# A change to a kernel

A Trainium2 kernel in raw Bass. Each change is traced through the code before it is run; then its result is given, and at the end why.

## The inputs

From the reference program:

~~~python
D_MODEL = 1024
BATCH = 1
SEQ = 256
DEPTH = 2
D_FF = 2816
EPS = 1e-6
FOURIER_GROUPS = 8
FOURIER_GROUP_DIM = 128
FOURIER_WIDTH = FOURIER_GROUPS * FOURIER_GROUP_DIM
DIL_PAIRS = ((128, 1), (512, 4), (2048, 16))
DIL_HEADS_PER_GROUP = 2
DIL_HEAD_DIM = 64
DIL_HEADS = DIL_HEADS_PER_GROUP * len(DIL_PAIRS)
DIL_WIDTH = DIL_HEADS * DIL_HEAD_DIM
DIL_OUT_WIDTH = DIL_HEADS_PER_GROUP * DIL_HEAD_DIM
DIFF_HEADS = 4
DIFF_HEAD_DIM = 64
DIFF_QK_WIDTH = DIFF_HEADS * 2 * DIFF_HEAD_DIM
DIFF_V_DIM = 2 * DIFF_HEAD_DIM
DIFF_V_WIDTH = DIFF_HEADS * DIFF_V_DIM
SUBLN_EPS = 1e-5
Q_BLOCK = 128
IN_WIDTH = FOURIER_WIDTH + 3 * DIL_WIDTH + 2 * DIFF_QK_WIDTH + DIFF_V_WIDTH
N_BRANCHES = 3
NUM_BUCKETS = 32
MAX_DISTANCE = 1024
N_BIAS_HEADS = DIL_HEADS + DIFF_HEADS
NEG_INF = -1e30
DEPTH_2 = 1
MOBA_HEADS = 8
MOBA_HEAD_DIM = 128
MOBA_WIDTH = MOBA_HEADS * MOBA_HEAD_DIM
MOBA_BLOCK = 256
MOBA_TOPK = 3
MOBA_QCHUNK = 32
ROPE_DIM = MOBA_HEAD_DIM // 4
ROPE_THETA = 500000.0
def setup_inputs(seed=0):
    out = dict(first_inputs(seed))
    for name, value in second_inputs(seed + 1).items():
        if name != "x":
            out[name + "_2"] = value
    return out
def setup_inputs(seed=0):
    import zlib
    import numpy as np
    out = dict(_drawn_inputs(seed))
    spreads = {}
    factors = {}
    for name, (base, spread) in spreads.items():
        noise = np.random.default_rng([zlib.crc32(name.encode()), seed]).standard_normal(out[name].shape)
        drawn = base * np.exp(spread * noise) if base else spread * noise
        out[name] = jnp.asarray(drawn.astype(out[name].dtype))
    for name, factor in factors.items():
        out[name] = (out[name] * factor).astype(out[name].dtype)
    return out
~~~

## The kernel

This version passes the check below. Parts that the changes do not touch are left out, as marked.

~~~python
import math
from contextlib import ExitStack
import concourse.bass as bass
from concourse import mybir
import numpy as np
F32 = mybir.dt.float32
U32 = mybir.dt.uint32
I32 = mybir.dt.int32
F32R = mybir.dt.float32r
ALU = mybir.AluOpType
ACT = mybir.ActivationFunctionType
AX = mybir.AxisListType
P = 128
TOK = 256
TT = TOK // P
D = 1024
# ... lines 17 to 22 left out
TILE = TILE_UNITS * UNIT
RING = 4
BUFS = 4
EPS1, EPS2, SUBLN_EPS = 1e-6, 1e-5, 1e-5
NEG = -1e30
DIL_PAIRS = ((128, 1), (512, 4), (2048, 16))
DIL_GROUPS, DIL_SLOTS, DH = 3, 2, 64
DIFF_HEADS = 4
BIAS_HEADS = DIL_GROUPS * DIL_SLOTS + DIFF_HEADS
BUCKETS, MAX_DISTANCE = 32, 1024
QK_CHUNKS = 2 * DIL_GROUPS + 2 * DIFF_HEADS
UNITS = DIL_SLOTS * TT + DIFF_HEADS * TT
DIL_UNITS = DIL_SLOTS * TT
# ... lines 36 to 39 left out
MERGE_BLOCKS = 3 * DC + DC + 1 + DIFF_HEADS
# ... lines 41 to 44 left out
GLA_HEADS, GLA_DV = 4, 256
# ... lines 46 to 48 left out
LEVELS = (64, 32, 16, 8, 4, 2, 1)
EXPERTS, TOPK = 32, 4
MOE_RING = DC
EXPERT_TILES = EXPERTS * DC + 4
EXTRA = 4
PAIRS = DC // 2
CAP = 64
PASSES = TOK // CAP
LAYER_STEPS, MOE_STEPS = 50, 2 * PAIRS + 1
ALPHA, LIMIT = 1.702, 7.0
FFN1, QK0, V10, V20, G0, OUT0, FFN2 = 0, 66, 80, 88, 96, 133, 141
LU = 207
ADA_COLS = 3
STARTS = (0, 75, 152)
MQK0, GQK0, LOW0, GR0, GV0, SG0, SOUT0 = 8, 24, 32, 33, 41, 49, 81
SU = 89
ST = 32
# ... lines 66 to 82 left out
K_ID, K_ONES, K_EPS, KONST = 0, 128, 384, 392
# ... lines 84 to 91 left out
AT_BIAS, AT_RING, AT_UNITS, AT_HS, AT_REST = 4384, 9504, 21792, 29984, 34080
SBUF_BASE, SBUF_FLOATS = 16512, 53208
def build(nc, stream, experts, x_in, konst_in, cpad_in, layer_in, lam_in, cols_in, relb_in, onehot_in, konst1_in,
          konst2_in, bias_rows, out):
    with ExitStack() as ctx:
# ... lines 97 to 101 left out
        def sem(name):
            return ctx.enter_context(nc.semaphore(name))
        x = sb("x", AT_X, [P, DC, TOK])
        small = sb("small", AT_SMALL, [P, 64])
# ... lines 106 to 114 left out
        bias = sb("bias", AT_BIAS, [P, BIAS_HEADS, TT, TOK])
# ... lines 116 to 121 left out
        sq = rest("sq", 0, DC, TOK)
        std = rest("std", 2048, 4 * TOK)
# ... lines 124 to 137 left out
        vc = rest("vc", 7680, TT, 512)
# ... lines 139 to 141 left out
        C_MAX, C_SUM, C_REC = (8, 10, 28), (12, 14, 30), (24, 26, 59)
        PT = rest("PT", 13824, 2, 768)
        oc = rest("oc", 15360, DIFF_HEADS, TOK)
        ocs = rest("ocs", 16384, DIFF_HEADS, 2, TOK, dt=F32R)
# ... lines 146 to 220 left out
                     rest("extra_out2", 2 * DC * P, D), rest("extra_out3", 12832, D)]
        std_tok = small[:, 32:34]
        rtok2 = small[:, 34:36]
        ysum = small[:, 40:42]
# ... lines 225 to 230 stand in the diff
        ones_tok = konst[:, K_ONES:K_ONES + TOK]
        eps_col = {EPS1: konst[:, K_EPS:K_EPS + 1], EPS2: konst[:, K_EPS + 1:K_EPS + 2]}
        one_col = konst[:, K_EPS + 2:K_EPS + 3]
        eps_both = konst[:, K_EPS + 3:K_EPS + 4]
# ... lines 235 to 237 left out
        before = konst2[:, K2_BEFORE:K2_BEFORE + P]
# ... lines 239 to 279 left out
        proj_ready, proj_taken = sem("proj_ready"), sem("proj_taken")
        logits_ready, scores_made, max_ready = sem("logits_ready"), sem("scores_made"), sem("max_ready")
        exp_ready, probs_ready = sem("exp_ready"), sem("probs_ready")
        pt_ready, pt_taken = sem("pt_ready"), sem("pt_taken")
        ob_ready, ob_hi, ob_taken = sem("ob_ready"), sem("ob_hi"), sem("ob_taken")
# ... lines 285 to 291 stand in the diff
        four_hi, four_ready = sem("four_hi"), sem("four_ready")
        gates_ready, sig_ready, ys_ready = sem("gates_ready"), sem("sig_ready"), sem("ys_ready")
        merged_made, merged_hi, merged_ready = sem("merged_made"), sem("merged_hi"), sem("merged_ready")
        out_ready = sem("out_ready")
        rot_ready, roped = sem("rot_ready"), sem("roped")
# ... lines 297 to 339 left out
        IN_PART, OUT_PART = slice(0, 2 * DC * P), slice(2 * DC * P, TILE)
# ... lines 341 to 361 left out
        def _(sp):
# ... lines 363 to 393 left out
            def first_expert_tile(j):
                part = IN_PART if j < 4 else slice(0, TILE)
                sp.dma_start(slot(j)[:, part], experts[j][:, part]).then_inc(moe_landed[j], 16)
# ... lines 397 to 415 left out
            def expert_pass(p):
                for j in range(4):
                    sp.wait_ge(hid_ready, p * (EXPERTS * PAIRS) + j // 2 + 1)
# ... lines 419 to 422 left out
                def rest_of_tiles(e, part):
# ... lines 424 to 426 left out
                    for j in range(4):
                        sp.wait_ge(moe_used, p * (EXPERTS * DC) + e * DC + (j - 3))
                        sp.dma_start(slot(4 + j)[:, part], experts[e * DC + (DC + j)][:, part]).then_inc(moe_landed[4 + j], 16)
# ... lines 430 to 451 left out
        def _(pool):
# ... lines 453 to 455 left out
            for g in range(4):
                heads = slice(2 * g, 2 * g + 2) if g < DIL_GROUPS else slice(2 * g, BIAS_HEADS)
                pool.wait_ge(vec_taken, g + 1)
                n = heads.stop - heads.start
                pool.dma_start(bias_rows[heads], vecs[heads, g, :].unsqueeze(1).to_broadcast([n, P, VEC])).then_inc(rows_written, 16)
            pool.wait_ge(rows_written, 4 * 16)
            for qt in range(TT):
                skew = bass.AP(bias_rows.tensor, (TOK - 1) - qt * P,
                               [[VEC - 1, P], [P * VEC, BIAS_HEADS], [1, TOK]])
                pool.dma_start(bias[:, :, qt, :], skew).then_inc(bias_landed, 16)
# ... lines 466 to 483 left out
        def _(a):
            def round_unit(l, k, g=0):
# ... lines 486 to 490 left out
                nc.scalar.activation(u_hi[buffer_of(l, k)][:, :], raw_unit(l, k), ACT.Copy).then_inc(unit_hi, 1)
            def next_unit(l, k):
                if k < LU:
                    round_unit(l, k)
                else:
                    assert place_of(l + 1, k - LU)[1] > 0
                    a.wait_ge(unit_started, l * LU + (k + 2))
                    nc.scalar.activation(u_hi[layer_buffer(k - LU)][:, :], raw_unit(l + 1, k - LU), ACT.Copy).then_inc(unit_hi, 1)
            def squares(q, sq=sq):
                for b in range(OUTS):
                    a.wait_ge(x_ready, q * OUTS + (b + 1))
                    nc.scalar.activation(sq[:, 2 * b:2 * b + 2, :], x[:, 2 * b:2 * b + 2, :], ACT.Square).then_inc(sq_ready, 1)
            def round_x(q, gain):
                for b in range(OUTS):
# ... lines 505 to 508 left out
                    nc.scalar.activation(sq[:, 2 * b:2 * b + 2, :], x[:, 2 * b:2 * b + 2, :], ACT.Square).then_inc(sq_ready, 1)
            def root(q, eps, bank=SSUM):
                a.wait_ge(ssum_ready, q + 1)
                nc.scalar.activation(std[:, 0:TOK], ps[:, bank, 0:TOK], ACT.Sqrt, bias=eps_col[eps],
                                     scale=1.0 / D).then_inc(std_ready, 1)
            def ffn(l, f):
                k0 = (FFN1, FFN2)[f]
                def move_gate(i, g=0):
                    a.wait_ge(gate_ready, f_count(l, f, i, g))
                    nc.scalar.activation(gu[:, (i - 1) % 4, 0, :], ps[:, 2 * (i % 2), TOK:2 * TOK], ACT.Copy).then_inc(gate_moved, 1)
                def move_up(i, g=0):
                    a.wait_ge(up_ready, f_count(l, f, i, g))
                    nc.scalar.activation(gu[:, (i - 1) % 4, 1, :], ps[:, 2 * (i % 2) + 1, TOK:2 * TOK], ACT.Copy).then_inc(up_moved, 1)
# ... lines 522 to 537 left out
                if l == 0 and f == 0:
                    nc.scalar.activation(both_weight[:, :], both_weight[:, :], ACT.Sqrt)
# ... lines 540 to 560 left out
            nc.scalar.activation(small[:, 36:37], one_col, ACT.Copy)
            def first_hi(b):
                a.wait_ge(x_ready, b + 1)
                for c in (2 * b, 2 * b + 1):
                    op = nc.scalar.activation(hs[:, c, 0, :], x[:, c, :], ACT.Copy, scale=lp_all[:, 0, LP_FFN1 + c:LP_FFN1 + c + 1])
                op.then_inc(h_hi, 1)
            def first_unit(k):
                a.wait_ge(tile_landed[0], 16)
                nc.scalar.activation(u_hi[k][:, :], ring[:, 0, k * UNIT:(k + 1) * UNIT], ACT.Copy).then_inc(unit_hi, 1)
            def take_vec(g):
                a.wait_ge(vec_ready, g + 1)
                nc.scalar.activation(vecs[0:BIAS_HEADS, g, :], ps[0:BIAS_HEADS, VEC_BANKS[g], :], ACT.Copy).then_inc(vec_taken, 1)
# ... lines 573 to 584 left out
            for l in range(LAYERS):
                ffn(l, 0)
                round_x(l * 3 + 1, LP_MIX)
                def take_proj(r):
# ... lines 589 to 591 left out
                    if r < 2:
                        nc.scalar.activation(vc[:, t, :], ps[:, 4 + t, :], ACT.Copy, scale=f).then_inc(proj_taken, 1)
                    elif r < 4:
                        nc.scalar.activation(vb[:, t, :], ps[:, 6 + t, 0:384], ACT.Copy, scale=f)
                        nc.scalar.activation(a_tok[:, t, 0:P], ps[:, 6 + t, 384:512], ACT.Copy, scale=f).then_inc(proj_taken, 1)
                    else:
                        n = 512 - half * P
                        nc.scalar.activation(a_tok[:, t, P + half * 512:P + half * 512 + n], ps[:, SECOND_VALUES[2 * half + t], 0:n],
                                             ACT.Copy, scale=f).then_inc(proj_taken, 1)
# ... lines 601 to 604 left out
                def exps(u):
                    a.wait_ge(max_ready, l * UNITS + u + 1)
                    cm, cs, su = C_MAX[u % 3], C_SUM[u % 3], S[u % 3]
                    if u < DIL_UNITS:
                        nc.scalar.activation(su[:, :], su[:, :], ACT.Exp, bias=small[:, cm:cm + 1], accum_out=small[:, cs:cs + 1]).then_inc(exp_ready, 1)
                    else:
                        for m in range(2):
                            half = su[:, m * TOK:(m + 1) * TOK]
                            e = nc.scalar.activation(half, half, ACT.Exp, bias=small[:, cm + m:cm + m + 1], accum_out=small[:, cs + m:cs + m + 1])
                        e.then_inc(exp_ready, 1)
                def take_pt(u):
                    a.wait_ge(pt_ready, l * UNITS + u + 1)
                    n = 768 if u < DIL_UNITS else 256
                    nc.scalar.activation(PT[:, u % 2, 0:n], ps[:, 4:6, :].rearrange("p a b -> p (a b)")[:, 0:n],
                                         ACT.Copy).then_inc(pt_taken, 1)
                for c in range(DC - 1):
                    round_unit(l, V10 + c + 3)
                    if c == 0:
                        a.wait_ge(lamdot_ready, l + 1)
                        nc.scalar.activation(small[:, 2:4], small[:, 0:2], ACT.Exp).then_inc(lamexp_ready, 1)
# ... lines 625 to 634 left out
                for u in range(UNITS + 1):
# ... lines 636 to 645 left out
                    if w == DIL_UNITS - 1:
                        a.wait_ge(ob_ready, l + 1)
                        nc.scalar.activation(obs[:, 0, :], ps[:, 6, 0:TOK], ACT.Copy).then_inc(ob_hi, 1)
                    if w >= DIL_UNITS and w % 2 == 1:
                        hh = (w - DIL_UNITS) // 2
                        a.wait_ge(oc_ready, l * DIFF_HEADS + hh + 1)
                        nc.scalar.activation(oc[:, hh, :], ps[:, 6, 0:TOK], ACT.Copy).then_inc(oc_taken, 1)
                a.wait_ge(oc_taken, l * DIFF_HEADS + DIFF_HEADS)
                nc.scalar.activation(sq[:, 0:4, :], oc[:, :, :], ACT.Square).then_inc(osq_ready, 1)
                for r in range(6, PROJ):
                    take_proj(r)
                def take_sines(j):
                    a.wait_ge(dft2_ready, l * (FOURIER_GROUPS // 2) + j + 1)
                    pq = ps[:, 2 + j % 2, :].rearrange("p (a b) -> p a b", b=TOK)
                    nc.scalar.activation(fsin[:, j % 2, :, 0:P - 1], pq[:, :, COSINES:TOK], ACT.Copy).then_inc(sines_taken, 1)
                def round_four(j):
                    a.wait_ge(four_made, l * (FOURIER_GROUPS // 2) + j + 1)
                    nc.scalar.activation(fours[:, 2 * j:2 * j + 2, 0, :], fraw[:, j % 2, :, :], ACT.Copy).then_inc(four_hi, 1)
# ... lines 664 to 673 stand in the diff
                            round_four((g - 5) // 2)
# ... lines 675 to 682 stand in the diff
                for m in range(DC):
                    for j in range(-(-37 * m // DC), -(-(37 * m + 24) // DC)):
                        round_unit(l, G0 + j + 3)
                    if m > 0:
                        round_merged(m - 1)
                    a.wait_ge(gates_scaled, l * DC + m + 1)
                    for j in range(3):
                        c = LP_BGATE + j * DC + m
                        e = nc.scalar.activation(sg[:, m % 2, j, :], sg[:, m % 2, j, :], ACT.Sigmoid, bias=lp_all[:, l, c:c + 1])
# ... lines 692 to 699 left out
            nc.scalar.activation(small[:, 36:37], one_col, ACT.Sqrt)
            for b in range(OUTS):
                a.wait_ge(x_ready, Q * OUTS + (b + 1))
                for c in (2 * b, 2 * b + 1):
                    op = nc.scalar.activation(sq[:, c, :], x[:, c, :], ACT.Square, scale=both_weight[:, c:c + 1])
                op.then_inc(sq_ready, 1)
            a.wait_ge(ssum_ready, Q + 1)
            nc.scalar.activation(std[:, 0:TOK], ps[:, SSUM, 0:TOK], ACT.Sqrt, bias=eps_both, scale=1.0 / D).then_inc(std_ready, 1)
            def round_h(c):
                a.wait_ge(h2_made, c + 1)
                nc.scalar.activation(hs[:, c, 0, :], h_raw[:, c, :], ACT.Identity, bias=mod[:, c:c + 1]).then_inc(h2_hi, 1)
            def take_pair(r, bank, dst, scale=1.0):
                a.wait_ge(proj_ready, L * PROJ + r + 1)
                nc.scalar.activation(dst, ps[:, bank, :].rearrange("p (a b) -> p a b", b=TOK), ACT.Copy, scale=scale).then_inc(proj_taken, 1)
            def take_tok(r, bank, dst):
                a.wait_ge(proj_ready, L * PROJ + r + 1)
                nc.scalar.activation(dst, ps[:, bank, :], ACT.Copy).then_inc(proj_taken, 1)
# ... lines 717 to 725 left out
            nc.scalar.activation(std[:, TOK:2 * TOK], ps[:, SSUM, 0:TOK], ACT.Sqrt, bias=eps_col[EPS1], scale=1.0 / D).then_inc(std_ready, 1)
# ... lines 727 to 734 left out
            def exps2(u):
                a.wait_ge(max_ready, U0 + u + 1)
                for m, (lo, hi) in enumerate(((0, 128), (128, 384))):
                    cm, cs, part = C_MAX[u % 3] + m, C_SUM[u % 3] + m, mS[u % 3][:, lo:hi]
                    e = nc.scalar.activation(part, part, ACT.Exp, bias=small[:, cm:cm + 1], accum_out=small[:, cs:cs + 1])
                e.then_inc(exp_ready, 1)
            for u in range(HEADS + 3):
# ... lines 742 to 744 left out
                if 2 <= u < HEADS + 2:
                    a.wait_ge(pt_ready, U0 + u - 1)
                    nc.scalar.activation(mPT[:, u % 2, :], ps[:, 4, 0:384], ACT.Copy).then_inc(pt_taken, 1)
                if u >= 3:
                    a.wait_ge(oa_ready, u - 2)
                    nc.scalar.activation(oas[:, u - 3, 0, :], ps[:, 6 + (u - 3) % 2, 0:TOK], ACT.Copy).then_inc(oa_hi, 1)
# ... lines 751 to 753 left out
                if u == HEADS - 1:
                    a.wait_ge(proj_ready, L * PROJ + 17)
                    nc.scalar.activation(glow[0:RANK, :], ps[0:RANK, 5, 0:TOK], ACT.Copy).then_inc(proj_taken, 1)
            def decay(v):
# ... lines 758 to 761 left out
                nc.scalar.activation(expd[:, :], gtmp[:, :], ACT.Exp, scale=1.0 / 16).then_inc(decay_ready, 1)
# ... lines 763 to 773 left out
            nc.scalar.activation(gtmp[:, :], gtmp[:, :], ACT.Exp, scale=-1.0).then_inc(sp_ready, 1)
            a.wait_ge(sp_ready, 2)
            nc.scalar.activation(gtmp[:, :], gtmp[:, :], ACT.Ln, bias=one_col).then_inc(sp_ready, 1)
# ... lines 777 to 785 left out
            for i in range(OUTS):
                a.wait_ge(go_taken, i + 1)
                nc.scalar.activation(sq[:, 2 * i:2 * i + 2, :], go[:, 2 * i:2 * i + 2, :], ACT.Square).then_inc(osq_ready, 1)
            def round_merged2(m):
                a.wait_ge(merged_made, L * DC + m + 1)
                nc.scalar.activation(ms2[:, m, 0, :], mraw2[:, m % 2, :], ACT.Copy).then_inc(merged_hi, 1)
            def sigmoids(m):
                a.wait_ge(gates_ready, L * DC + m + 1)
                for j in range(2):
                    c = C_BMERGE + j * DC + m
                    e = nc.scalar.activation(sg2[:, m % 2, j, :], ps[:, 2 + 2 * (m % 2), j * TOK:(j + 1) * TOK], ACT.Sigmoid,
                                             bias=cols[:, c:c + 1])
# ... lines 798 to 800 left out
            a.wait_ge(ossum_ready, L + 1)
            nc.scalar.activation(std[:, :], ps[:, 0:2, :].rearrange("p a b -> p (a b)"), ACT.Sqrt, bias=eps_col[EPS2],
                                 scale=1.0 / GLA_DV).then_inc(ostd_ready, 1)
            for k in range(SG0 + 3, SG0 + 6):
                round_unit(L, k + 3)
            for i in range(GLA_HEADS):
                a.wait_ge(go_made, i + 1)
                nc.scalar.activation(gos[:, 2 * i:2 * i + 2, 0, :], go[:, 2 * i:2 * i + 2, :], ACT.Copy).then_inc(go_hi, 1)
# ... lines 809 to 826 left out
            nc.scalar.activation(rlog[:, :], ps[:, 0, 0:TOK], ACT.Copy).then_inc(route_taken, 1)
            a.wait_ge(ssum_ready, Q + 3)
            nc.scalar.activation(std_tok, ps[:, 6, 0:TT], ACT.Sqrt, bias=eps_col[EPS2], scale=1.0 / D).then_inc(std_ready, 1)
            def take_htok(i):
                half, t = divmod(i, TT)
                a.wait_ge(htok_ready, i + 1)
                nc.scalar.activation(h_tok[:, t, half * 512:half * 512 + 512], ps[:, 2 + i, :], ACT.Copy, scale=rtok2[:, t:t + 1]).then_inc(htok_taken, 1)
# ... lines 834 to 844 left out
            nc.scalar.activation(total[:, :], ps[:, 1, 0:EXPERTS], ACT.Copy).then_inc(route_taken, 1)
            a.wait_ge(route_ready, 3)
            nc.scalar.activation(wtT[:, :], ps[:, 1, 0:TOK], ACT.Copy).then_inc(route_taken, 1)
            a.wait_ge(rows_ready, 2)
            for i, bank in enumerate((0, 7)):
                nc.scalar.activation(gate_rows[:, i * 512:(i + 1) * 512], ps[:, bank, :], ACT.Copy).then_inc(rows_taken, 1)
            for i, bank in enumerate((0, 7)):
                part = slice(i * CAP, (i + 1) * CAP)
                nc.scalar.activation(gate_half[part, :], ps[part, bank, :], ACT.Copy).then_inc(rows_taken, 1)
            a.wait_ge(flags_ready, 1)
            again = a.value_load(flags[0:1, 1:2], min_val=0, max_val=1)
            def take_places(n, b):
                a.wait_ge(placeT_ready, n + 1)
                nc.scalar.activation(placeT[:, b, :], ps[:, 5, 0:TOK], ACT.Copy).then_inc(placeT_taken, 1)
            def take_hidden(n, j):
                a.wait_ge(hid_ready, n * PAIRS + (j + 1))
                nc.scalar.activation(hid_tok[:, j % 2, :], ps[:, j % 2, 0:2 * P], ACT.Copy).then_inc(htok_copied, 1)
            def expert_step(n, j, b, last=False):
                a.wait_ge(glu_ready, n * PAIRS + (j + 1))
                nc.scalar.activation(sig[:, j % 2, :, :], glu[:, j % 2, :, :], ACT.Sigmoid, scale=ALPHA).then_inc(esig_ready, 1)
# ... lines 865 to 890 left out
            for i in range(2):
                nc.scalar.activation(norm_rows[:, i * 512:(i + 1) * 512], ps[:, (2, 5)[i], :], ACT.Copy).then_inc(rows_taken, 1)
# ... lines 893 to 901 left out
            nc.scalar.activation(ystd, ysum, ACT.Sqrt, bias=eps_col[EPS2], scale=1.0 / D).then_inc(std_ready, 1)
        @block.vector
        def _(v):
# ... lines 905 to 907 left out
            def low_unit(l, k, g=0):
# ... lines 909 to 912 left out
                nc.vector.tensor_tensor(u_lo[b][:, :], raw, u_hi[b][:, :].bitcast(F32), ALU.subtract).then_inc(unit_lo, 1)
            def recip_std(q):
                v.wait_ge(std_ready, q + 1)
                nc.vector.reciprocal(rstd[:, 0:TOK], std[:, 0:TOK]).then_inc(rstd_ready, 1)
                v.wait_ge(rstd_ready, q + 1)
            def sum_squares(q):
# ... lines 919 to 921 left out
                nc.vector.tensor_tensor(sqsum[:, :], sq[:, 0, :], sq[:, 1, :], ALU.add).then_inc(sqsum_ready, 1)
# ... lines 923 to 955 left out
            def ffn(l, f, gain):
# ... lines 957 to 967 left out
                def act_of(i, g=0):
# ... lines 969 to 978 left out
                    nc.vector.tensor_tensor(acts[:, s, 1, :], gu[:, s, 1, :], acts[:, s, 0, :].bitcast(F32), ALU.subtract).then_inc(act_ready, 1)
# ... lines 980 to 1016 left out
            step(nc.vector.tensor_reduce(quarters[:, :], ident.rearrange("p (a b) -> p b a", b=32), AX.X, ALU.add))
# ... lines 1018 to 1021 left out
            def first_low(k):
                v.wait_ge(unit_hi, k + 1)
                nc.vector.tensor_tensor(u_lo[k][:, :], ring[:, 0, k * UNIT:(k + 1) * UNIT], u_hi[k][:, :].bitcast(F32), ALU.subtract).then_inc(unit_lo, 1)
# ... lines 1025 to 1035 left out
            for l in range(LAYERS):
                step.base, step.k = l * LAYER_STEPS, first_k
                ffn(l, 0, LP_MIX)
                for r in range(QK_CHUNKS):
# ... lines 1040 to 1047 left out
                    if r == 2:
                        v.wait_ge(lam_landed, 16)
                        step(nc.vector.tensor_copy(lamt[:, :], lamv[:, l, :]))
                        for i in range(2):
                            q, k = lamt[:, i * 2 * DH:i * 2 * DH + DH], lamt[:, i * 2 * DH + DH:(i + 1) * 2 * DH]
                            op = nc.vector.tensor_tensor_reduce(lam_terms[:, i, :], q, k, 1.0, 0.0, ALU.mult, ALU.add, small[:, i:i + 1])
# ... lines 1054 to 1064 left out
                def set_lambda():
                    v.wait_ge(lamexp_ready, l + 1)
                    step(nc.vector.tensor_scalar(small[:, 6:7], lp_all[:, l, LP_SUBLN:LP_SUBLN + 1], lp_all[:, l, LP_LAMI + 1:LP_LAMI + 2], None, ALU.mult))
                    step(nc.vector.tensor_scalar(small[:, 5:6], small[:, 2:3], lp_all[:, l, LP_LAMI:LP_LAMI + 1], None, ALU.add))
                    step(nc.vector.tensor_tensor(small[:, 4:5], small[:, 3:4], small[:, 5:6], ALU.subtract))
                def scores(u):
# ... lines 1071 to 1074 left out
                    if u < DIL_UNITS:
                        head, qt = divmod(u, TT)
                        lo = ps[:, b:b + 2, :].rearrange("p a b -> p (a b)")[:, 0:768].rearrange("p (a b) -> p a b", b=TOK)
                        bi = bias[:, head:head + 5:2, qt, :]
                        dst = S[u % 3][:, :].rearrange("p (a b) -> p a b", b=TOK)
                    else:
                        hh, qt = divmod(u - DIL_UNITS, TT)
                        lo = ps[:, b:b + 2, 0:TOK]
                        bi = bias[:, 6 + hh, qt, :].unsqueeze(1).to_broadcast([P, 2, TOK])
# ... lines 1084 to 1088 left out
                    if u < DIL_UNITS:
                        op = nc.vector.tensor_reduce(small[:, c:c + 1], S[u % 3][:, :], AX.X, ALU.max, negate=True)
                    else:
                        op = nc.vector.tensor_reduce(small[:, c:c + 2], dst, AX.X, ALU.max, negate=True)
                    op.then_inc(max_ready, 1)
                def probs(u):
                    v.wait_ge(exp_ready, l * UNITS + u + 1)
                    cs, cr, su = C_SUM[u % 3], C_REC[u % 3], S[u % 3]
                    if u < DIL_UNITS:
                        step(nc.vector.reciprocal(small[:, cr:cr + 1], small[:, cs:cs + 1]))
                        op = nc.vector.tensor_scalar(su[:, :], su[:, :], small[:, cr:cr + 1], None, ALU.mult)
                    else:
                        step(nc.vector.reciprocal(small[:, cr:cr + 2], small[:, cs:cs + 2]))
                        step(nc.vector.tensor_scalar(su[:, TOK:512], su[:, TOK:512], small[:, cr + 1:cr + 2], small[:, 4:5], ALU.mult, ALU.mult))
                        op = nc.vector.scalar_tensor_tensor(out=su[:, 0:TOK], in0=su[:, 0:TOK], scalar=small[:, cr:cr + 1],
# ... lines 1104 to 1119 left out
                for u in range(UNITS):
                    if u + 3 < UNITS:
                        scores(u + 3)
                    if u == DIL_UNITS + 1:
                        v.wait_ge(ob_hi, l + 1)
                        nc.vector.tensor_tensor(obs[:, 1, :], ps[:, 6, 0:TOK], obs[:, 0, :].bitcast(F32), ALU.subtract).then_inc(ob_taken, 1)
# ... lines 1126 to 1129 left out
                def combine_four(j):
                    v.wait_ge(sines_taken, l * (FOURIER_GROUPS // 2) + j + 1)
                    cosines = ps[:, 2 + j % 2, :].rearrange("p (a b) -> p a b", b=TOK)
                    sines, dst = fsin[:, j % 2, :, 0:P - 1], fraw[:, j % 2, :, :]
                    nc.vector.tensor_copy(dst[:, :, 0:COSINES:P], cosines[:, :, 0:COSINES:P])
                    nc.vector.tensor_tensor(dst[:, :, 1:P], cosines[:, :, 1:P], sines, ALU.add)
                    nc.vector.tensor_tensor(dst[:, :, TOK - 1:P:-1], cosines[:, :, 1:P], sines, ALU.subtract).then_inc(four_made, 1)
                def low_four(j):
# ... lines 1138 to 1144 stand in the diff
                combine_four(2)
                low_four(1)
                v.wait_ge(four_ready, l * (FOURIER_GROUPS // 2) + 2)
# ... lines 1148 to 1161 stand in the diff
                for m in range(DC):
                    for j in range(-(-37 * m // DC), -(-(37 * m + 24) // DC)):
                        low_unit(l, G0 + j + 3)
                    if m > 0:
                        low_merged(m - 1)
# ... lines 1167 to 1189 left out
            extra_steps = step.k - first_k - LAYER_STEPS
            step.base = LAYERS * LAYER_STEPS + extra_steps
# ... lines 1192 to 1196 left out
            def low_h(c):
                v.wait_ge(h2_hi, c + 1)
                nc.vector.scalar_tensor_tensor(out=hs[:, c, 1, :], in0=h_raw[:, c, :], scalar=mod[:, c:c + 1], in1=hs[:, c, 0, :].bitcast(F32),
                                               op0=ALU.add, op1=ALU.subtract).then_inc(h2_ready, 1)
# ... lines 1201 to 1221 left out
            nc.vector.reciprocal(rstd[:, TOK:2 * TOK], std[:, TOK:2 * TOK]).then_inc(rstd_ready, 1)
# ... lines 1223 to 1229 left out
            step(nc.vector.tensor_tensor(route_w[:, :, :], router, mod[:, 3 * DC:4 * DC].unsqueeze(2).to_broadcast([P, DC, EXPERTS]), ALU.mult))
            step(nc.vector.tensor_reduce(shift_w[:, :], route_w.rearrange("p c e -> p e c"), AX.X, ALU.add))
            step(nc.vector.tensor_tensor(route_w[:, :, :], router, modgain[:, DC:2 * DC].unsqueeze(2).to_broadcast([P, DC, EXPERTS]), ALU.mult))
            def rope(i):
# ... lines 1234 to 1237 left out
                step(nc.vector.tensor_tensor(rt, rp, sinT.unsqueeze(1).to_broadcast([ROT, 2, TOK]), ALU.mult))
                step(nc.vector.tensor_tensor(qs, qs, cosT.unsqueeze(1).to_broadcast([ROT, 2, TOK]), ALU.mult))
# ... lines 1240 to 1249 left out
            def low_oa(i):
                v.wait_ge(oa_hi, i + 1)
                nc.vector.tensor_tensor(oas[:, i, 1, :], ps[:, 6 + i % 2, 0:TOK], oas[:, i, 0, :].bitcast(F32), ALU.subtract).then_inc(oa_taken, 1)
            for u in range(HEADS + 4):
                if u < HEADS:
# ... lines 1255 to 1261 left out
                    nc.vector.tensor_reduce(small[:, c:c + 1], mS[u % 3][:, 0:128], AX.X, ALU.max, negate=True)
                    nc.vector.tensor_reduce(small[:, c + 1:c + 2], mS[u % 3][:, 128:384], AX.X, ALU.max, negate=True).then_inc(max_ready, 1)
                    low_unit(L, GQK0 + u + 4)
                if 1 <= u <= HEADS:
# ... lines 1266 to 1268 left out
                    step(nc.vector.reciprocal(small[:, cr:cr + 2], small[:, cs:cs + 2]))
                    nc.vector.tensor_scalar(su[:, 0:128], su[:, 0:128], small[:, cr:cr + 1], None, ALU.mult)
                    nc.vector.tensor_scalar(su[:, 128:384], su[:, 128:384], small[:, cr + 1:cr + 2], None, ALU.mult).then_inc(probs_ready, 1)
                if u >= 4:
                    low_oa(u - 4)
            def add_level(i):
                for t in range(TT):
# ... lines 1276 to 1278 left out
                    if i == 1:
                        mask = level_mask(i - 1).unsqueeze(1).to_broadcast([P, GLA_HEADS, P])
                        op = nc.vector.tensor_tensor(acc[:, t, :, :], sc, mask, ALU.mult)
                    else:
                        mask = level_mask(i - 1).bitcast(U32).unsqueeze(1).to_broadcast([P, GLA_HEADS, P])
# ... lines 1284 to 1287 left out
            for hh in range(GLA_HEADS):
                op = nc.vector.tensor_scalar(lg[:, hh, :], ps[:, 6 + hh // 2, hh % 2 * TOK:(hh % 2 + 1) * TOK], cols[:, C_GLAB + hh:C_GLAB + hh + 1], None, ALU.add)
# ... lines 1290 to 1298 left out
            for i, s in enumerate((P,) + LEVELS):
# ... lines 1300 to 1306 left out
                nc.vector.tensor_tensor(gv_[:, :, 1, :], bv[:, :, 1, :], ref, ALU.subtract).then_inc(diff_ready, 1)
# ... lines 1308 to 1326 left out
            def low_go(i):
                cs = slice(2 * i, 2 * i + 2)
                v.wait_ge(go_hi, i + 1)
                nc.vector.tensor_tensor(gos[:, cs, 1, :], go[:, cs, :], gos[:, cs, 0, :].bitcast(F32), ALU.subtract).then_inc(gla_ready, 1)
            v.wait_ge(ostd_ready, L + 1)
# ... lines 1332 to 1348 left out
            def low_merged2(m):
                v.wait_ge(merged_hi, L * DC + m + 1)
                nc.vector.tensor_tensor(ms2[:, m, 1, :], mraw2[:, m % 2, :], ms2[:, m, 0, :].bitcast(F32), ALU.subtract).then_inc(merged_ready, 1)
# ... lines 1352 to 1390 left out
            nc.vector.reciprocal(rtok2, std_tok).then_inc(rstd_ready, 1)
# ... lines 1392 to 1405 left out
            nc.vector.tensor_reduce(sel[:, :, :], sels.rearrange("p t k e -> p t e k"), AX.X, ALU.add).then_inc(picks_made, 1)
# ... lines 1407 to 1438 left out
            def expert_step(p, e, j, b, after=True, places=True, last=False):
                n = p * EXPERTS + e
                moe.base, moe.k = before_experts + p * (EXPERTS * MOE_STEPS + 1) + 1 + e * MOE_STEPS, 2 * j + (1 if j > 1 and not last else 0)
                v.wait_ge(turned, n * PAIRS + (j + 1))
# ... lines 1443 to 1449 left out
                v.wait_ge(glu_ready, n * PAIRS + (j + 1))
                moe(nc.vector.tensor_scalar(lin[:, j % 2, :, :], lin[:, j % 2, :, :], -LIMIT, 1.0, ALU.max, ALU.add))
                moe(nc.vector.tensor_tensor(lin[:, j % 2, :, :], lin[:, j % 2, :, :], glu[:, j % 2, :, :], ALU.mult))
                v.wait_ge(esig_ready, n * PAIRS + (j + 1))
# ... lines 1454 to 1516 left out
            nc.vector.reciprocal(yrec, ystd).then_inc(rstd_ready, 1)
# ... lines 1518 to 1522 left out
        def _(pe):
# ... lines 1524 to 1530 left out
            def sum_partitions(q, bank=SSUM):
                pe.wait_ge(sqsum_ready, q + 1)
                mm_(ps[:, bank, 0:TOK], ones, sqsum[:, :], start=True, stop=True).then_inc(ssum_ready, 1)
# ... lines 1534 to 1638 left out
            for i in range(OUTS):
                for c in range(2 * i, 2 * i + 2):
                    for t in range(TT):
                        mm = nc.tensor.transpose(ps[:, 4 + i, c % 2 * TOK + t * P:c % 2 * TOK + (t + 1) * P], x_tok[:, t, c * P:(c + 1) * P], ident)
# ... lines 1643 to 1650 left out
            for l in range(LAYERS):
# ... lines 1652 to 1656 left out
                for r in range(QK_CHUNKS // 2):
# ... lines 1658 to 1671 left out
                    if r == SSUM:
                        for t in range(TT):
                            mm = nc.tensor.transpose(ps[:, 7, t * P:(t + 1) * P], rstd[:, t * P:(t + 1) * P], ident)
                        mm.then_inc(rtok_ready, 1)
                pe.wait_ge(rtok_taken, l + 1)
                def logits(u):
# ... lines 1678 to 1680 left out
                    if u < DIL_UNITS:
                        head, qt = divmod(u, TT)
                        jobs = [(head, g, DIL_GROUPS + g) for g in range(DIL_GROUPS)]
                    else:
                        hh, qt = divmod(u - DIL_UNITS, TT)
                        jobs = [(m, 2 * DIL_GROUPS + hh, 2 * DIL_GROUPS + DIFF_HEADS + hh) for m in range(2)]
                    for i, (half, cq, ck) in enumerate(jobs):
                        rows = slice(half * DH, (half + 1) * DH)
                        col = 2 * i if u >= DIL_UNITS else i
                        mm = mm_(ps[:, b + col // 2, col % 2 * TOK:(col % 2 + 1) * TOK], qk[rows, cq, qt * P:(qt + 1) * P],
                                 qk[rows, ck, :], start=True, stop=True)
                    mm.then_inc(logits_ready, 1)
                def transposes(u):
# ... lines 1694 to 1696 left out
                    for i in range(6 if u < DIL_UNITS else 2):
                        mm = nc.tensor.transpose(ps[:, 4 + i // 4, i % 4 * P:(i % 4 + 1) * P], S[u % 3][:, i * P:(i + 1) * P], ident)
                    mm.then_inc(pt_ready, 1)
                def weighted_values(u):
                    pe.wait_ge(pt_taken, l * UNITS + u + 1)
                    if u < DIL_UNITS:
                        half, qt = divmod(u, TT)
                        for i in range(6):
                            hd = 2 * (i // 2) + half
                            mm = mm_(ps[half * DH:(half + 1) * DH, 6, qt * P:(qt + 1) * P], vb[:, i % 2, hd * DH:(hd + 1) * DH],
                                     PT[:, u % 2, i * P:(i + 1) * P], start=i == 0, stop=i == 5)
                        if u == DIL_UNITS - 1:
                            mm.then_inc(ob_ready, 1)
                    else:
                        hh, qt = divmod(u - DIL_UNITS, TT)
                        if qt == 0 and hh == 0:
                            pe.wait_ge(ob_taken, l + 1)
# ... lines 1714 to 1721 stand in the diff
                    project_tok(l, V10 + c, c, FIRST_VALUES, (512, 512), c == DC - 1)
                    if c in EARLY_LOGITS:
                        u = EARLY_LOGITS.index(c)
                        if u < 2:
# ... lines 1726 to 1752 left out
                for g in range(FOURIER_GROUPS):
# ... lines 1754 to 1757 left out
                    if g == 1:
                        pe.wait_ge(proj_taken, l * PROJ + PROJ)
                    for t in range(TT):
                        mm = mm_(ps[:, 4 + g % 2, 0:TOK], a_tok[:, t, g * P:(g + 1) * P], dseq[:, t, :], start=t == 0, stop=t == TT - 1)
# ... lines 1762 to 1772 stand in the diff
                        n = 37 * m + at + c
                        if n % DC == 0:
                            pe.wait_ge(unit_lo, unit_count(l, G0 + n // DC))
                        k = layer_buffer(G0 + n // DC)
# ... lines 1777 to 1780 left out
                for m in range(DC):
# ... lines 1782 to 1793 left out
                    if m == 0:
                        pe.wait_ge(yc_ready, l + 1)
                    branch(m, 33, ps[:, b0 + 3, 0:TOK], ocs, DIFF_HEADS).then_inc(ys_ready, 1)
# ... lines 1797 to 1822 left out
            mm_(ps[:, SSUM, 0:TOK], ones, sqsum[:, :], start=True, stop=True).then_inc(ssum_ready, 1)
# ... lines 1824 to 1845 left out
            for u in range(HEADS + 3):
# ... lines 1847 to 1862 left out
                if 2 <= u < HEADS + 2:
# ... lines 1864 to 1866 left out
                    for i in range(3):
                        mm = nc.tensor.transpose(ps[:, 4, i * P:(i + 1) * P], mS[(u - 2) % 3][:, i * P:(i + 1) * P], ident)
# ... lines 1869 to 1881 left out
            for hh in range(GLA_HEADS):
                mm = mm_(ps[:, 6 + hh // 2, hh % 2 * TOK:(hh % 2 + 1) * TOK], glaw[:, hh * P:(hh + 1) * P], glow[0:RANK, :], start=True, stop=True)
# ... lines 1884 to 1921 left out
            for c in range(DC):
                hh = c // 2
# ... lines 1924 to 1945 left out
            for hh in range(GLA_HEADS):
                pe.wait_ge(osq_ready, L + hh + 1)
                for i in range(2):
                    mm = mm_(ps[:, hh // 2, hh % 2 * TOK:(hh % 2 + 1) * TOK], ones, sq[:, 2 * hh + i, :], start=i == 0, stop=i == 1)
            mm.then_inc(ossum_ready, 1)
            pe.wait_ge(go_taken, OUTS)
            mm_(ps[:, 7, 0:EXPERTS], ones, shift_w[:, :], start=True, stop=True).then_inc(base_ready, 1)
# ... lines 1953 to 1959 left out
            pe.wait_ge(ostd_ready, L + 1)
# ... lines 1961 to 1997 left out
            def rows(half, bank):
                mm_(ps[:, bank, :], ones, diag[:, half * 4:half * 4 + 4, :], start=True, stop=True).then_inc(rows_ready, 1)
# ... lines 2000 to 2043 left out
            def turn(n, j, first=False):
                pe.wait_ge(htok_copied, n * PAIRS + (j + 1))
                if not first:
                    pe.wait_ge(glu_ready, n * PAIRS + j)
# ... lines 2048 to 2050 left out
            def expert_out(p, e, j, first=False, last=False):
                n = p * EXPERTS + e
                pe.wait_ge(eact_ready, n * PAIRS + (j + 1))
# ... lines 2054 to 2247 left out
    cut = np.cumsum([0, D, D, D, 512, 512, D, D, RANK, D, D])
# ... lines 2249 to 2307 left out
~~~

## The check

Each version is built for the chip and then run in the instruction-level simulator with its race detector on. The run must end, and the outputs must be finite and agree with the reference within bounds. A version can fail by a data race, a semaphore race, a deadlock, NaN or inf, wrong values, a read of memory that it has not written, or a refusal by the build. The simulator fills memory that was never written with NaN and refuses most reads of bytes that still belong to an earlier tile.

## Change 1, to the kernel above

~~~diff
--- before.py
+++ after.py
@@ -225,6 +225,7 @@
         ystd = small[:, 44:46]
         yrec = small[:, 46:48]
         rtok = small[:, 16:18]
+        osum = small[:, 48:56]
         ps = ctx.enter_context(nc.psum_tensor("ps", [P, 8, 512], F32))
         ident = konst[:, K_ID:K_ID + P]
         ones = konst[:, K_ONES:K_ONES + P]
@@ -285,7 +286,7 @@
         oc_ready, oc_taken = sem("oc_ready"), sem("oc_taken")
         oa_ready, oa_hi, oa_taken = sem("oa_ready"), sem("oa_hi"), sem("oa_taken")
         osq_ready, ossum_ready, ostd_ready = sem("osq_ready"), sem("ossum_ready"), sem("ostd_ready")
-        oc_made, oc_hi, yc_ready = sem("oc_made"), sem("oc_hi"), sem("yc_ready")
+        oc_made, oc_turned, oc_hi, yc_ready = sem("oc_made"), sem("oc_turned"), sem("oc_hi"), sem("yc_ready")
         lamdot_ready, lamexp_ready = sem("lamdot_ready"), sem("lamexp_ready")
         dft1_ready, dft1_taken = sem("dft1_ready"), sem("dft1_taken")
         dft2_ready, sines_taken, four_made = sem("dft2_ready"), sem("sines_taken"), sem("four_made")
@@ -664,10 +665,9 @@
                 for g in range(FOURIER_GROUPS):
                     a.wait_ge(dft1_ready, l * FOURIER_GROUPS + g + 1)
                     nc.scalar.activation(dft1[:, g % 2, :], ps[:, 4 + g % 2, 0:TOK], ACT.Copy).then_inc(dft1_taken, 1)
-                    if g == 5:
+                    if g == 1:
                         a.wait_ge(ossum_ready, l + 1)
-                        nc.scalar.activation(std[:, :], ps[:, 0:2, :].rearrange("p a b -> p (a b)"), ACT.Sqrt, bias=eps_col[SUBLN_EPS],
-                                             scale=1.0 / P).then_inc(ostd_ready, 1)
+                        nc.scalar.activation(osum, osum, ACT.Sqrt, bias=eps_col[SUBLN_EPS], scale=1.0 / P).then_inc(ostd_ready, 1)
                     if g >= 3 and g % 2:
                         take_sines((g - 3) // 2)
                         if g >= 5:
@@ -675,8 +675,8 @@
                 take_sines(3)
                 round_four(2)
                 round_four(3)
-                a.wait_ge(oc_made, l * DIFF_HEADS + DIFF_HEADS)
-                nc.scalar.activation(ocs[:, :, 0, :], oc[:, :, :], ACT.Copy).then_inc(oc_hi, 1)
+                a.wait_ge(oc_turned, l + 1)
+                nc.scalar.activation(ocs[:, :, 0, :], ps[:, 0:2, :].rearrange("p a (b c) -> p (a b) c", c=TOK), ACT.Copy, scale=small[:, 6:7]).then_inc(oc_hi, 1)
                 def round_merged(m):
                     a.wait_ge(merged_made, l * DC + m + 1)
                     nc.scalar.activation(ms[:, m, 0, :], mraw[:, m % 2, :], ACT.Copy).then_inc(merged_hi, 1)
@@ -1138,7 +1138,13 @@
                     v.wait_ge(four_hi, l * (FOURIER_GROUPS // 2) + j + 1)
                     nc.vector.tensor_tensor(fours[:, 2 * j:2 * j + 2, 1, :], fraw[:, j % 2, :, :], fours[:, 2 * j:2 * j + 2, 0, :].bitcast(F32),
                                             ALU.subtract).then_inc(four_ready, 1)
+                v.wait_ge(osq_ready, l + 1)
+                nc.vector.tensor_reduce(osum, sq[:, 0:4, :].rearrange("p a (b c) -> p (a b) c", c=P), AX.X, ALU.add).then_inc(ossum_ready, 1)
                 combine_four(0)
+                v.wait_ge(ostd_ready, l + 1)
+                step(nc.vector.reciprocal(osum, osum))
+                heads = oc.rearrange("p a (b c) -> p (a b) c", c=P)
+                nc.vector.tensor_tensor(heads, heads, osum.unsqueeze(2).to_broadcast([P, 2 * DIFF_HEADS, P]), ALU.mult).then_inc(oc_made, 1)
                 combine_four(1)
                 low_four(0)
                 v.wait_ge(four_ready, l * (FOURIER_GROUPS // 2) + 1)
@@ -1148,14 +1154,10 @@
                 combine_four(3)
                 low_four(2)
                 low_four(3)
-                v.wait_ge(ostd_ready, l + 1)
-                for h in range(DIFF_HEADS):
-                    part = std[:, h * TOK:(h + 1) * TOK]
-                    step(nc.vector.reciprocal(part, part))
-                    nc.vector.scalar_tensor_tensor(out=oc[:, h, :], in0=oc[:, h, :], scalar=small[:, 6:7], in1=part,
-                                                   op0=ALU.mult, op1=ALU.mult).then_inc(oc_made, 1)
                 v.wait_ge(oc_hi, l + 1)
-                nc.vector.tensor_tensor(ocs[:, :, 1, :], oc[:, :, :], ocs[:, :, 0, :].bitcast(F32), ALU.subtract).then_inc(yc_ready, 1)
+                oc_columns = ps[:, 0:2, :].rearrange("p a (b c) -> p (a b) c", c=TOK)
+                nc.vector.scalar_tensor_tensor(out=ocs[:, :, 1, :], in0=oc_columns, scalar=small[:, 6:7], in1=ocs[:, :, 0, :].bitcast(F32),
+                                               op0=ALU.mult, op1=ALU.subtract).then_inc(yc_ready, 1)
                 def low_merged(m):
                     v.wait_ge(merged_hi, l * DC + m + 1)
                     nc.vector.tensor_tensor(ms[:, m, 1, :], mraw[:, m % 2, :], ms[:, m, 0, :].bitcast(F32), ALU.subtract).then_inc(merged_ready, 1)
@@ -1714,8 +1716,8 @@
                         if qt == 0 and hh >= 1:
                             pe.wait_ge(oc_taken, l * DIFF_HEADS + hh)
                         for i in range(2):
-                            mm = mm_(ps[:, 6, qt * P:(qt + 1) * P], vc[:, i, hh * P:(hh + 1) * P],
-                                     PT[:, u % 2, i * P:(i + 1) * P], start=i == 0, stop=i == 1)
+                            mm = mm_(ps[:, 6, qt * P:(qt + 1) * P], PT[:, u % 2, i * P:(i + 1) * P], vc[:, i, hh * P:(hh + 1) * P],
+                                     start=i == 0, stop=i == 1)
                         if qt == 1:
                             mm.then_inc(oc_ready, 1)
                 for c in range(DC):
@@ -1762,11 +1764,11 @@
                     mm.then_inc(dft1_ready, 1)
                     if g >= 1:
                         dft_channels(g - 1)
-                    if g == 3:
-                        pe.wait_ge(osq_ready, l + 1)
-                        for i in range(2):
-                            mm = mm_(ps[:, i, :], ones, sq[:, 2 * i:2 * i + 2, :], start=True, stop=True)
-                        mm.then_inc(ossum_ready, 1)
+                    if g == 5:
+                        pe.wait_ge(oc_made, l + 1)
+                        for i in range(2 * DIFF_HEADS):
+                            mm = nc.tensor.transpose(ps[:, i // 4, i % 4 * P:(i % 4 + 1) * P], oc[:, i // 2, i % 2 * P:(i % 2 + 1) * P], ident)
+                        mm.then_inc(oc_turned, 1)
                 dft_channels(FOURIER_GROUPS - 1)
                 def branch(m, at, dst, src, chunks):
                     for c in range(chunks):
~~~

### Trace

1. The hunks in order.
- H1: new view `osum = small[:, 48:56]`, 8 fp32 columns.
- H2: new semaphore `oc_turned`.
- H3 (ScalarE): the Sqrt moves from g == 5 to g == 1 and works in place on `osum`. It no longer reads PSUM banks 0:2 or writes `std`.
- H4 (ScalarE): `ocs[:, :, 0, :]` is filled from banks 0:2 with `scale=small[:, 6:7]`, behind `oc_turned`.
- H5 (VectorE): reduce of `sq[:, 0:4, :]` into `osum` (increments `ossum_ready`), reciprocal, one multiply of `oc` (increments `oc_made`).
- H6 (VectorE): the four-head loop goes; the low part is computed from banks 0:2.
- H7 (TensorE): operands of the differential value matmul into bank 6 are swapped.
- H8 (TensorE): the ones-matmuls at g == 3 give way to eight transposes of `oc` into banks 0 and 1 at g == 5.

2. Does the layout agree end to end? The Trainium skill, "TensorE: Matmul & The Clock Gate", states that a matmul computes the stationary operand transposed times the moving one. With `PT[:, u % 2, i * P:...]` [keys, queries] stationary and `vc[:, i, hh * P:...]` [keys, dv] moving, `ps[:, 6, qt * P:...]` is [query, dv]. So `oc[p, hh, qt*128 + d]` is token qt*128+p, channel d. The rearrange with c=128 gives groups a*2+b = hh*2+qt, 8 of them, matching 8 columns of `osum`; the sum runs over dv and `scale=1.0 / P` divides by 128. Transposes: i=0 takes `oc[:, 0, 0:128]` to bank 0 columns 0:128; i=3 takes head 1, qt 1 to bank 0 columns 384:512; i=7 takes head 3, qt 1 to bank 1 columns 384:512. The reader's view with c=256 gives index 2*bank + b = head. The gain `small[:, 6:7]` is per channel and is applied after the transpose, where channels lie on partitions. The arithmetic equals the old one.

3. Is `small[:, 48:56]` free and written first? Printed uses are columns 0 to 6, 8 to 17, 24 to 36, 40:42, 44:48 and 59:61. None lies in 48 to 55. The first access is the `tensor_reduce` write. Other uses of `small` may lie in lines left out.

4. Do the counts hold? `oc_made` now rises once per layer; its one printed waiter is `pe.wait_ge(oc_made, l + 1)`: 1 at l=0, 2 at l=1. The later section uses `go_made` by name. `ossum_ready`, `osq_ready` and `ostd_ready` still rise once per layer, so the later waits at `L + 1` keep their meaning. `oc_turned` is 1, then 2, as waited for.

5. Is the `osum` chain ordered? Square (`osq_ready`), reduce (`ossum_ready`), Sqrt (`ostd_ready`), `step(reciprocal)`, multiply (`oc_made`), transposes (`oc_turned`), ScalarE copy (`oc_hi`), VectorE low part (`yc_ready`). Each link has a wait. The reciprocal-to-multiply read on one engine rests on `step`, whose body is left out; its uses in `probs` and `set_lambda` place it on a producer ahead of a dependent op. The write to `oc` follows the Square's read through `osq_ready`. At l=1 the reduce overwrites `osum` after `osq_ready` 2, which ScalarE raises after passing `oc_turned` 1, itself behind `oc_made` 1.

6. Is there a cycle? ScalarE at g=1 waits for the reduce, which needs only the Square issued before the loop. VectorE then runs `combine_four(0)`, needing `take_sines(0)` at ScalarE g=3, which needs TensorE up to about g=3. `ostd_ready` is already 1. TensorE at g=5 waits for `oc_made`, which needs nothing from TensorE beyond that. ScalarE's `oc_turned` wait comes after `round_four(3)`, later than TensorE's g=5. No cycle appears in the printed lines; `dft_channels` is left out.

7. Does the step count change? The removed loop called `step` four times per layer (h=0 to 3); the new code calls it once. The diff leaves `LAYER_STEPS, MOE_STEPS = 50, ...` untouched. Each layer begins with `step.base, step.k = l * LAYER_STEPS, first_k`. After the loop, `extra_steps = step.k - first_k - LAYER_STEPS` and `step.base = LAYERS * LAYER_STEPS + extra_steps`. The wait value is therefore formed from base and k, with 50 taken as the increments per layer.

8. Running the numbers. The `extra_steps` line is computed from the last layer only, so surplus steps belong to the last layer and layer 0 makes exactly 50 in the passing code. After the change layer 0 makes 50 − 4 + 1 = 47. Whether `first_k` offsets both layers alike, the semaphore stands at first_k + 47 when layer 1 starts. With `DEPTH = 2` layer 1 sets base 50, and its first step asks for 50 + first_k + 1 while its own increment brings the count to first_k + 48. The shortfall is 3, and only VectorE raises that count, behind the wait. After the loop the base would be 100 + (x − 3) against a true total of 94 + x, again 3 short: the correction covers one layer of two.

9. Could the constant be a stride with slack? An absolute wait on base + k leaves no slack unless padding increments are added. The body of `step`, the value of `LAYERS` and the layer's last lines (1167 to 1189) are left out, so padding or an assert there cannot be read. The printed base lines show a fixed count of 50 that the diff no longer meets. With `LAYERS` equal to 1 the `extra_steps` line would absorb the difference, but `next_unit` reads `raw_unit(l + 1, ...)` and the reference has two layers.

10. Remaining places: banks 0 and 1. The transposes write them at g=5, later than the old matmuls at g=3, so earlier readers are no worse ordered. Reads now end later, at `yc_ready`. The Trainium skill, "PSUM — Partial Sum Buffer", warns that two engines on one bank and quadrant collide, reads included. ScalarE's read precedes VectorE's through `oc_hi`. The next TensorE writes are the gate matmuls with bank `b0`; sigmoid and branch waits at lines 1782 to 1793 are left out, and the printed `pe.wait_ge(yc_ready, l + 1)` sits only before `ps[:, b0 + 3, ...]`. The removed `pe.wait_ge(osq_ready, l + 1)` is implied by `oc_made`. A bank race at m=0 of layer 0 cannot be shown or excluded from printed lines.

11. Operands. H6 takes one tensor input from PSUM, the limit on VectorE. The fp32 transposes write 4-byte elements inside one bank each. `scale=small[:, 6:7]` is a [128, 1] pointer, written by `set_lambda` in a stepped op well before `oc_made`. `PT` as stationary is [128, 128]. Nothing here is refused.

12. Weighing. Data layout, new semaphores and operands close. A possible bank race on banks 0 and 1 in layer 0 would come earlier but depends on unprinted lines. The step count fault is certain on every schedule given the printed base arithmetic: layer 0 makes 47 increments where 50 are assumed, so VectorE's first step in layer 1 waits for a value 3 too high and every engine stalls behind it. The forecast is a deadlock at the start of the second layer.

Verdict before the run: it deadlocks (chance of passing: 12 in 100).

### Result

The version deadlocked.

~~~text
DeadlockException: Deadlock detected!
simulate(): machine quiescent with 21 timeline(s) still parked — deadlock:
  core 0 I-1696: parked on SemWait { wait: SyncWait { sync_type: semaphore, id: 136, ant_name: Some("ssum_ready"), wait_mode: sem_ge_imm, wait_value: Some(4), wait_reg: None }, receive_overhead_ns: 8 }
  core 0 I-358: parked on SemWait { wait: SyncWait { sync_type: semaphore, id: 106, ant_name: Some("unit_lo"), wait_mode: sem_ge_imm, wait_value: Some(213), wait_reg: None }, receive_overhead_ns: 0 }
  core 0 I-4097: parked on SemWait { wait: SyncWait { sync_type: semaphore, id: 251, ant_name: Some("dve_step"), wait_mode: sem_ge_imm, wait_value: Some(54), wait_reg: None }, receive_overhead_ns: 7 }
[cut]
~~~

## Trying a fix

Steps 7 and 8 found this fault. VectorE's `dve_step` wait for 54 equals 50 + `first_k` + 1 if `first_k` is 3, likely; layer 0 supplies 47 steps. The `ssum_ready` wait for 4 belongs to layer 1's first norm. `LAYER_STEPS` must become 47.

~~~diff
--- before.py
+++ after.py
@@ -55,5 +55,5 @@
 CAP = 64
 PASSES = TOK // CAP
-LAYER_STEPS, MOE_STEPS = 50, 2 * PAIRS + 1
+LAYER_STEPS, MOE_STEPS = 47, 2 * PAIRS + 1
 ALPHA, LIMIT = 1.702, 7.0
 FFN1, QK0, V10, V20, G0, OUT0, FFN2 = 0, 66, 80, 88, 96, 133, 141
~~~

With 47 the base of layer 1 meets the count that layer 0 leaves, and `extra_steps` still carries any surplus of the last layer, so later bases agree too. The risk is a fault hidden behind the stall, above all on banks 0 and 1 if TensorE writes them at m=0 before `yc_ready`, or an overlap of `small[:, 48:56]` with an unprinted view. Layer 0 ran without a reported race, which makes a pass likely. Chance of passing: 88 in 100.

The patched version passed the check.

The pass bears out 47 as the count that layer 0 makes, which is the count that layer 1's base needs. The bases after the loop follow from the same constant, and `extra_steps` carries whatever the last layer makes beyond 47. Most of the `step` calls and the body of `step` are left out, so 47 comes from the old 50 less four calls plus one, not from a count of the printed calls. It cures the fault, gives up nothing of the change and adds no order; the patched version was not run on a chip. The value 3 for `first_k` was a guess at left-out lines, marked as likely. The forecast's two risks, banks 0 and 1 and an overlap of `small[:, 48:56]`, raised nothing in the simulator.

## Why change 1 failed

The rule comes from the code: `step.base, step.k = l * LAYER_STEPS, first_k` assumes that each earlier layer made exactly `LAYER_STEPS` stepped increments. Before the change the loop over `DIFF_HEADS` supplied four of those 50, so layer 1's base met the count that layer 0 left. A chip would hang too (not run): the Trainium skill, "Debugging Trainium Hangs", lists unsatisfiable semaphore waits as a cause.

The trace in hindsight. Steps 7 and 8 decided it, and they hold: the patched version passes with 47. Steps 5, 8 and 9 rested on the unprinted body of `step`, `first_k` and `LAYERS`. The `dve_step` wait settles the doubt of step 9: no padding or assert covers the gap. The possible race on banks 0 and 1 in step 10 rested on left-out waits. The patched version keeps those lines and the race detector raised nothing, which settles it for the simulator only; on a chip it is not run.

To carry over. When a change adds or removes calls to a helper that waits on an absolute semaphore value built from a per-layer constant, recount the calls per layer and compare the result with that constant. A correction term computed after the loop from the last trip does not fix the bases of the trips inside it.
